# Hybrid retention/MLA/conformer kernel: start-up and input-norm sums moved, padded rope keys for attention, first and last convolution columns in two partial sums, new pacing

A Trainium2 kernel in Tile, reviewed for correctness before it was run.

## The reference

~~~python
import jax, jax.numpy as jnp
from jax import lax
import numpy as np
D_MODEL = 2048
BATCH = 1
SEQ = 256
DEPTH = 2
N_RET_HEADS = 8
RET_HEAD_DIM = 128
RET_WIDTH = N_RET_HEADS * RET_HEAD_DIM
N_MLA_HEADS = 8
MLA_NOPE_DIM = 128
MLA_ROPE_DIM = 64
MLA_QK_DIM = MLA_NOPE_DIM + MLA_ROPE_DIM
MLA_V_DIM = 128
MLA_Q_RANK = 512
MLA_KV_RANK = 512
MLA_WIDTH = N_MLA_HEADS * MLA_V_DIM
MIX_WIDTH_A = RET_WIDTH + MLA_WIDTH
SPLIT_A = (RET_WIDTH, 2 * RET_WIDTH, 3 * RET_WIDTH,
           3 * RET_WIDTH + MLA_Q_RANK,
           3 * RET_WIDTH + MLA_Q_RANK + MLA_KV_RANK,
           3 * RET_WIDTH + MLA_Q_RANK + MLA_KV_RANK + MLA_ROPE_DIM)
IN_WIDTH_A = SPLIT_A[-1] + MIX_WIDTH_A
CONV_WIDTH = D_MODEL
CONV_KERNEL = 31
IN_WIDTH_C = 3 * CONV_WIDTH
CHUNK = 128
Q_BLOCK = 128
ROPE_BASE = 10000.0
EPS = 1e-6
N_EVEN = (DEPTH + 1) // 2
N_ODD = DEPTH // 2
kernel_name = 'hybrid_retention_mla_conformer'
def rms_norm(x, g):
    xf = x.astype(jnp.float32)
    y = xf * lax.rsqrt(jnp.mean(xf * xf, axis=-1, keepdims=True) + EPS)
    return (y * g.astype(jnp.float32)).astype(x.dtype)
def layer_norm(x, g, b):
    xf = x.astype(jnp.float32)
    mu = jnp.mean(xf, axis=-1, keepdims=True)
    xc = xf - mu
    y = xc * lax.rsqrt(jnp.mean(xc * xc, axis=-1, keepdims=True) + EPS)
    return (y * g.astype(jnp.float32) + b.astype(jnp.float32)).astype(x.dtype)
def rope(x, pos):
    d = x.shape[-1]
    inv = ROPE_BASE ** (-jnp.arange(0, d, 2, dtype=jnp.float32) / d)
    ang = pos.astype(jnp.float32)[..., None] * inv
    cos = jnp.cos(ang)[:, :, None, :]
    sin = jnp.sin(ang)[:, :, None, :]
    xf = x.astype(jnp.float32)
    x1, x2 = xf[..., : d // 2], xf[..., d // 2:]
    out = jnp.concatenate([x1 * cos - x2 * sin, x2 * cos + x1 * sin], axis=-1)
    return out.astype(x.dtype)
def retention_chunkwise(q, k, v):
    f32 = jnp.float32
    B, S, H, dk = q.shape
    dv = v.shape[-1]
    nc = S // CHUNK
    log_g = jnp.log1p(-(2.0 ** (-5.0 - jnp.arange(H, dtype=f32))))
    qc = q.astype(f32).reshape(B, nc, CHUNK, H, dk)
    kc = k.astype(f32).reshape(B, nc, CHUNK, H, dk) * (dk ** -0.5)
    vc = v.astype(f32).reshape(B, nc, CHUNK, H, dv)
    idx = jnp.arange(CHUNK, dtype=f32)
    rel = idx[:, None] - idx[None, :]
    causal = rel >= 0
    dmask = jnp.where(causal[None], jnp.exp(log_g[:, None, None] * jnp.where(causal, rel, 0.0)[None]), 0.0)
    scores = jnp.einsum('bnihd,bnjhd->bnhij', qc, kc) * dmask
    inner = jnp.einsum('bnhij,bnjhe->bnihe', scores, vc)
    to_end = jnp.exp(log_g[None, :] * (CHUNK - 1.0 - idx)[:, None])
    kv = jnp.einsum('bnjhd,jh,bnjhe->bnhde', kc, to_end, vc)
    chunk_decay = jnp.exp(log_g * CHUNK)[None, :, None, None]
    def step(state, kv_n):
        return chunk_decay * state + kv_n, state
    _, prev = lax.scan(step, jnp.zeros((B, H, dk, dv), f32), jnp.moveaxis(kv, 1, 0))
    prev = jnp.moveaxis(prev, 0, 1)
    from_start = jnp.exp(log_g[None, :] * (idx + 1.0)[:, None])
    cross = jnp.einsum('bnihd,ih,bnhde->bnihe', qc, from_start, prev)
    return (inner + cross).reshape(B, S, H, dv)
def causal_attention_blocked(q, k, v):
    f32 = jnp.float32
    B, S, H, d = q.shape
    dv = v.shape[-1]
    nb = S // Q_BLOCK
    scale = d ** -0.5
    kf = k.astype(f32)
    vf = v.astype(f32)
    qb = jnp.moveaxis(q.astype(f32).reshape(B, nb, Q_BLOCK, H, d), 1, 0)
    key_pos = jnp.arange(S)
    neg = jnp.finfo(f32).min
    def one_block(args):
        q_blk, bi = args
        s = jnp.einsum('bqhd,bkhd->bhqk', q_blk, kf) * scale
        q_pos = bi * Q_BLOCK + jnp.arange(Q_BLOCK)
        s = jnp.where((key_pos[None, :] <= q_pos[:, None])[None, None], s, neg)
        p = jax.nn.softmax(s, axis=-1)
        return jnp.einsum('bhqk,bkhe->bqhe', p, vf)
    out = lax.map(one_block, (qb, jnp.arange(nb)))
    return jnp.moveaxis(out, 0, 1).reshape(B, S, H, dv)
def layer_retention_mla(x, pos, norm_g, w_in, q_a_norm_g, w_q_b, kv_a_norm_g, w_kv_b,
                        q_norm_g, k_norm_g, ret_norm_g, w_out):
    B, S, _ = x.shape
    h = rms_norm(x, norm_g)
    proj = h @ w_in
    rq, rk, rv, cq, ckv, krope, gate = jnp.split(proj, list(SPLIT_A), axis=-1)
    rq = rope(rq.reshape(B, S, N_RET_HEADS, RET_HEAD_DIM), pos)
    rk = rope(rk.reshape(B, S, N_RET_HEADS, RET_HEAD_DIM), pos)
    rv = rv.reshape(B, S, N_RET_HEADS, RET_HEAD_DIM)
    ret = retention_chunkwise(rq, rk, rv)
    ret = rms_norm(ret, ret_norm_g.reshape(N_RET_HEADS, RET_HEAD_DIM)).reshape(B, S, RET_WIDTH)
    q = (rms_norm(cq, q_a_norm_g) @ w_q_b).reshape(B, S, N_MLA_HEADS, MLA_QK_DIM)
    kv = (rms_norm(ckv, kv_a_norm_g) @ w_kv_b).reshape(B, S, N_MLA_HEADS, MLA_NOPE_DIM + MLA_V_DIM)
    k_nope, v = kv[..., :MLA_NOPE_DIM], kv[..., MLA_NOPE_DIM:]
    k_rope = jnp.broadcast_to(krope[:, :, None, :], (B, S, N_MLA_HEADS, MLA_ROPE_DIM))
    k = jnp.concatenate([k_nope, k_rope], axis=-1)
    q = rms_norm(q, q_norm_g)
    k = rms_norm(k, k_norm_g)
    q = jnp.concatenate([q[..., :MLA_NOPE_DIM], rope(q[..., MLA_NOPE_DIM:], pos)], axis=-1)
    k = jnp.concatenate([k[..., :MLA_NOPE_DIM], rope(k[..., MLA_NOPE_DIM:], pos)], axis=-1)
    att = causal_attention_blocked(q, k, v).reshape(B, S, MLA_WIDTH)
    mix = jnp.concatenate([ret, att], axis=-1).astype(x.dtype) * jax.nn.silu(gate)
    return x + mix @ w_out
def layer_conformer_conv(x, norm_g, w_in, conv_w, conv_b, ln_g, ln_b, w_out):
    h = rms_norm(x, norm_g)
    a, b, gate = jnp.split(h @ w_in, 3, axis=-1)
    u = a * jax.nn.sigmoid(b)
    u = lax.conv_general_dilated(
        u, conv_w[:, None, :].astype(u.dtype), window_strides=(1,),
        padding=[(CONV_KERNEL - 1, 0)], dimension_numbers=('NWC', 'WIO', 'NWC'),
        feature_group_count=CONV_WIDTH) + conv_b
    u = jax.nn.silu(layer_norm(u, ln_g, ln_b))
    return x + (u * jax.nn.silu(gate)) @ w_out
def setup_inputs(seed: int = 0) -> dict:
    key = jax.random.key(seed)
    ks = jax.random.split(key, 24)
    f32 = jnp.float32
    def nrm(k, shape, scale):
        return jax.random.normal(k, shape, f32) * scale
    def gain(k, shape):
        return 1.0 + 0.02 * jax.random.normal(k, shape, f32)
    x = jax.random.normal(ks[0], (BATCH, SEQ, D_MODEL), f32)
    offs = jax.random.randint(ks[1], (BATCH, 1), 0, 1024, dtype=jnp.int32)
    positions = offs + jnp.arange(SEQ, dtype=jnp.int32)[None, :]
    E, O = N_EVEN, N_ODD
    return {
        'x': x,
        'positions': positions,
        'a_norm_g': gain(ks[2], (E, D_MODEL)),
        'a_w_in': nrm(ks[3], (E, D_MODEL, IN_WIDTH_A), D_MODEL ** -0.5),
        'a_q_a_norm_g': gain(ks[4], (E, MLA_Q_RANK)),
        'a_w_q_b': nrm(ks[5], (E, MLA_Q_RANK, N_MLA_HEADS * MLA_QK_DIM), MLA_Q_RANK ** -0.5),
        'a_kv_a_norm_g': gain(ks[6], (E, MLA_KV_RANK)),
        'a_w_kv_b': nrm(ks[7], (E, MLA_KV_RANK, N_MLA_HEADS * (MLA_NOPE_DIM + MLA_V_DIM)), MLA_KV_RANK ** -0.5),
        'a_q_norm_g': gain(ks[8], (E, MLA_QK_DIM)),
        'a_k_norm_g': gain(ks[9], (E, MLA_QK_DIM)),
        'a_ret_norm_g': gain(ks[10], (E, RET_WIDTH)),
        'a_w_out': nrm(ks[11], (E, MIX_WIDTH_A, D_MODEL), MIX_WIDTH_A ** -0.5),
        'c_norm_g': gain(ks[12], (O, D_MODEL)),
        'c_w_in': nrm(ks[13], (O, D_MODEL, IN_WIDTH_C), D_MODEL ** -0.5),
        'c_conv_w': nrm(ks[14], (O, CONV_KERNEL, CONV_WIDTH), CONV_KERNEL ** -0.5),
        'c_conv_b': 0.02 * jax.random.normal(ks[15], (O, CONV_WIDTH), f32),
        'c_ln_g': gain(ks[16], (O, CONV_WIDTH)),
        'c_ln_b': 0.02 * jax.random.normal(ks[17], (O, CONV_WIDTH), f32),
        'c_w_out': nrm(ks[18], (O, CONV_WIDTH, D_MODEL), CONV_WIDTH ** -0.5),
    }
def reference(x, positions, a_norm_g, a_w_in, a_q_a_norm_g, a_w_q_b, a_kv_a_norm_g, a_w_kv_b,
              a_q_norm_g, a_k_norm_g, a_ret_norm_g, a_w_out,
              c_norm_g, c_w_in, c_conv_w, c_conv_b, c_ln_g, c_ln_b, c_w_out):
    for layer in range(DEPTH):
        i = layer // 2
        if layer % 2 == 0:
            x = layer_retention_mla(x, positions, a_norm_g[i], a_w_in[i], a_q_a_norm_g[i], a_w_q_b[i],
                                    a_kv_a_norm_g[i], a_w_kv_b[i], a_q_norm_g[i], a_k_norm_g[i],
                                    a_ret_norm_g[i], a_w_out[i])
        else:
            x = layer_conformer_conv(x, c_norm_g[i], c_w_in[i], c_conv_w[i], c_conv_b[i],
                                     c_ln_g[i], c_ln_b[i], c_w_out[i])
    return x
_drawn_inputs = setup_inputs
def setup_inputs(seed=0):
    import zlib
    import numpy as np
    out = dict(_drawn_inputs(seed))
    spreads = {}
    factors = {'a_norm_g': 3.225,
     'a_q_a_norm_g': 8.0,
     'a_kv_a_norm_g': 8.0,
     'a_q_norm_g': 8.0,
     'a_k_norm_g': 8.0,
     'a_ret_norm_g': 20.629,
     'c_norm_g': 6.096,
     'c_conv_b': 11.728,
     'c_ln_g': 26.868,
     'c_ln_b': 26.642}
    for name, (base, spread) in spreads.items():
        noise = np.random.default_rng([zlib.crc32(name.encode()), seed]).standard_normal(out[name].shape)
        drawn = base * np.exp(spread * noise) if base else spread * noise
        out[name] = __import__('jax').numpy.asarray(drawn.astype(out[name].dtype))
    for name, factor in factors.items():
        out[name] = (out[name] * factor).astype(out[name].dtype)
    return out
~~~

## The kernel before

This version passed the check below.

Parts that the change does not touch are left out, as marked.

~~~python
from contextlib import ExitStack
import concourse.bass as bass
import concourse.bacc as bacc
import concourse.tile as tile
from concourse import mybir
F32 = mybir.dt.float32
F32R = mybir.dt.float32r
I32 = mybir.dt.int32
AF = mybir.ActivationFunctionType
ALU = mybir.AluOpType
AX = mybir.AxisListType
PSUM = bass.MemoryType.PSUM
P = 128
T = 256
D = 2048
KT = D // P
EPS = 1e-6
HEADS = 8
NOPE = 128
ROPE = 64
QK = NOPE + ROPE
SCALE = QK ** -0.5
TAPS = 31
RVC = 272
TAP_US = 0.396
TICK_US = 2.7
X1_US = 5.0
LN_LAG = 2.5
WARM = 9
ENG = {mybir.EngineType.PE, mybir.EngineType.Activation, mybir.EngineType.DVE}
MAGIC = 12582912.0
TWO_PI = 6.283185307179586
C1 = 6.28125
C2 = 0.0019340515136718750
C3 = TWO_PI - C1 - C2
HALF_PI = 1.5707963267948966
PI_LO = 3.1415925
CA = dict(g=0, invp=16, sgn=17, inv=18)
CA_N = 18 + 32
CB = dict(qa=0, kva=4, ret=8, qn=16, kn=17, cg=18, cb=34, lg=50, lb=66, qr=82, kr=146, cw=210)
CB_1 = 210
CB_N = CB_1 + KT * TAPS
def body(ctx, tc, a):
    nc = tc.nc
    act = nc.scalar.activation
    V = nc.vector
    G = nc.gpsimd
    wpool = ctx.enter_context(tc.tile_pool(name="wpool", bufs=1))
    spool = ctx.enter_context(tc.tile_pool(name="spool", bufs=1))
    cpool = ctx.enter_context(tc.tile_pool(name="cpool", bufs=1))
    tpool = ctx.enter_context(tc.tile_pool(name="tpool", bufs=6))
    mpool = ctx.enter_context(tc.tile_pool(name="mpool", bufs=2))
    psm = ctx.enter_context(tc.tile_pool(name="psm", bufs=4, space=PSUM))
    psx = ctx.enter_context(tc.tile_pool(name="psx", bufs=4, space=PSUM))
# ... lines 55 to 58 left out
    def slot(i, dt=F32):
        return spool.tile([P, 2048], dt, tag=f"s{i}", name=nm(f"s{i}"))
    def tmp(dt=F32):
        return tpool.tile([P, 512], dt, tag="t", name=nm("t"))
    def small(n=16):
        return mpool.tile([P, n], F32, tag=f"m{n}", name=nm("m"), bufs=8)
    def mmps():
        return psm.tile([P, 512], F32, tag="mm", name=nm("mm"))
    def auxps():
        return psx.tile([P, 512], F32, tag="aux", name=nm("aux"))
    def ts(out, in0, s1, s2, op0, op1, eng=None):
        (eng or V).tensor_scalar(out=out, in0=in0, scalar1=s1, scalar2=s2, op0=op0, op1=op1)
    def tt(out, in0, in1, op, eng=None):
        (eng or V).tensor_tensor(out=out, in0=in0, in1=in1, op=op)
    def stt(out, in0, s, in1, op0, op1):
        V.scalar_tensor_tensor(out=out, in0=in0, scalar=s, in1=in1, op0=op0, op1=op1)
    def two(ap):
# ... lines 76 to 79 left out
    due = []
    def later(n, fn):
        due.append((clock[0] + n, len(due), fn))
    conv_on = [None]
    lanes = [[], []]
    def tick(mid=False):
        clock[0] += 0.5
        if conv_on[0] and not mid:
            conv_on[0]()
        while True:
# ... lines 90 to 94 left out
            e[2]()
    def seq(start, steps, per=1):
        for i, f in enumerate(steps):
            later(start + i // per, f)
# ... lines 99 to 102 left out
    class Stream:
# ... lines 104 to 113 left out
        def dma_to(self, u):
            while self.dma_n < min(u + 1, len(self.units)):
# ... lines 116 to 118 left out
                r = wpool.tile([P, n], F32, tag="raw", name=nm("raw"), bufs=3)
# ... lines 120 to 130 left out
        def hi_to(self, j):
            while self.hi_n < min(j + 1, 2 * len(self.units)):
# ... lines 133 to 135 left out
                hi = wpool.tile([P, n], F32R, tag="whi", name=nm("whi"), bufs=5)
# ... lines 137 to 139 left out
        def lo_to(self, j):
            while self.lo_n < min(j + 1, 2 * len(self.units)):
                u, h, n = self.part(self.lo_n)
                lo = wpool.tile([P, n], F32R, tag="wlo", name=nm("wlo"), bufs=4)
# ... lines 144 to 154 left out
    st = Stream()
    def mm3(ps, l, r, start, stop):
        (lh, ll), (rh, rl) = l, r
        mm = nc.tensor.matmul
        mm(ps, lh, rh, start=start, stop=False, skip_group_check=True)
        mm(ps, lh, rl, start=False, stop=False, skip_group_check=True)
        mm(ps, ll, rh, start=False, stop=stop, skip_group_check=True)
    def rs_chain(out, src, dim):
        n = out.shape[1]
        pn = out.shape[0]
        def t():
            return tmp()[:pn, :n] if n > 16 else small()[:pn, :n]
        v = t()
        ts(v, src, 1.0 / dim, EPS, ALU.mult, ALU.add)
        y = t()
        act(y, v, AF.Ln)
        act(y, y, AF.Exp, scale=-0.5)
        q = t()
        stt(q, y, -0.5, y, ALU.mult, ALU.mult)
        tt(q, q, v, ALU.mult)
        stt(out, q, 1.5, y, ALU.add, ALU.mult)
    u_cq = [st.add(a["w_first"][u], V) for u in range(8)]
    u_ckv = [st.add(a["w_in"][i], V) for i in range(4)]
    u_rv = [[st.add(a["w_rv"][2 * c + h], V) for h in range(2)] for c in range(4)]
    u_qk, u_b = {}, {}
    for h in range(HEADS):
        u_qk[h] = [st.add(a["w_in"][4 + 2 * h + i], V) for i in range(2)]
        if h < 7:
            u_b[h] = st.add(a["w_qb"][h] if h < 3 else a["w_kvb"][(2, 3, 0, 1)[h - 3]], V)
    u_gate = [st.add(a["w_in"][20 + i], V) for i in range(16)]
    u_out = [st.add(a["w_out"][i], V) for i in range(16)]
    u_ab = [st.add(a["c_in"][i], V if i < 2 else G) for i in range(32)]
    u_cg = [st.add(a["c_in"][32 + i], G) for i in range(16)]
    u_co1 = [st.add(a["c_out1"][i], V) for i in range(8)]
    u_co2 = [st.add(a["c_out2"][i], V) for i in range(8)]
    ca = cpool.tile([P, CA_N], F32, name="ca")
    cb = cpool.tile([P, CB_N], F32, name="cb")
    ident = cpool.tile([P, P], F32, name="ident")
    amask = cpool.tile([P, T], F32, name="amask")
    ones = cpool.tile([P, P], F32, name="ones")
    posi = slot(11, I32)
    G.memset(ones[:, :], 1.0)
    ones_r = cpool.tile([P, P], F32R, name="ones_r")
    nc.scalar.preload_act_table_set("silu_and_others")
    act(ones_r[:, :], ones[:, :], AF.Copy)
    warm = auxps()
    for _ in range(WARM):
        nc.tensor.matmul(warm[:, 0:P], ones[:, :], ones[:, :], start=True, stop=True)
    nc.sync.dma_start(ca[:, :], a["ca"])
    xr = [slot(0), slot(1)]
    xh = [slot(2, F32R), slot(3, F32R)]
    xl = [slot(4, F32R), slot(5, F32R)]
    def kk(tiles, k):
        return tiles[k // 8][:, (k % 8) * T:(k % 8 + 1) * T]
    dmask = slot(10)
    def x_load(q):
        nc.sync.dma_start(xr[q // 4][:, (q % 4) * 512:(q % 4 + 1) * 512], a["x"][:, q * 512:(q + 1) * 512])
    def consts(what):
        if what == 0:
            nc.sync.dma_start(posi[:, 0:T + 2], a["pos"])
            nc.sync.dma_start(cb[:, 0:CB_1], a["cb"][:, 0:CB_1])
        elif what == 1:
            nc.sync.dma_start(dmask[:, :], a["dmask"])
        elif what == 2:
            nc.sync.dma_start(ident[:, :], a["ident"])
            nc.sync.dma_start(amask[:, :], a["amask"])
        else:
            nc.sync.dma_start(cb[:, CB_1:CB_N], a["cb"][:, CB_1:CB_N])
    def x_first():
        for k in range(2):
            nc.sync.dma_start(xr[0][:, k * T:(k + 1) * T], a["x"][:, k * T:(k + 1) * T])
            if k == 0:
                st.first()
    st.before[u_cq[0]] = [x_first]
    for q in range(1, 8):
        st.before[u_cq[q]] = [lambda q=q: x_load(q)]
    st.before[u_ckv[0]] = [lambda: consts(0)]
    st.before[u_rv[2][0]] = [lambda: consts(1)]
    st.before[u_rv[3][0]] = [lambda: consts(2)]
    st.before[u_rv[3][1]] = [lambda: consts(3)]
    sq = slot(6)
    def x_split(q):
        st.dma_to(q)
        for k in range(2 * q, 2 * q + 2):
            g = ca[:, k:k + 1]
            act(kk(xh, k), kk(xr, k), AF.Copy, scale=g)
            stt(kk(xl, k), kk(xr, k), g, kk(xh, k).bitcast(F32), ALU.mult, ALU.subtract)
            if k < 2:
                st.hi_to(k)
                st.lo_to(k)
        xq = xr[q // 4][:, (q % 4) * 512:(q % 4 + 1) * 512]
        if q == 0:
            tt(sq[:, 0:512], xq, xq, ALU.mult, G)
        else:
            tt(sq[:, 512:1024], xq, xq, ALU.mult, G)
            tt(sq[:, 0:512], sq[:, 0:512], sq[:, 512:1024], ALU.add, G)
        if q == 7:
            tt(sq[:, 0:256], sq[:, 0:256], sq[:, 256:512], ALU.add, G)
    R = cpool.tile([P, T], F32, tag="R", name="R")
    e0 = cpool.tile([P, 1280], F32, tag="e", name="e0")
    Rt = cpool.tile([P, 2], F32, name="Rt")
    def token_cols(dst, acc, dim):
        ps = auxps()
        for t in range(2):
            nc.tensor.matmul(ps[:, t:t + 1], acc[:, t * P:(t + 1) * P], ones[:, 0:1], start=True, stop=True)
        rs_chain(dst, ps[:, 0:2], dim)
    def bcast_rs(dst, acc, dim):
        n = dst.shape[1]
        ps = auxps()
        nc.tensor.matmul(ps[:, :n], ones[:, :], acc, start=True, stop=True)
        rs_chain(dst, ps[:, :n], dim)
    def kgroup(units, ncols, nk, rhs, hook=None, bank=mmps):
        banks = [bank() for _ in range(ncols // 2)]
        total = len(units) * nk
        k = 0
        for u in units:
            for h in range(2):
                if hook:
                    hook(k)
                hi, lo = st.half(u, h)
                for i in range(nk // 2):
                    for c in range(ncols):
                        o = (i * ncols + c) * P
                        mm3(banks[c // 2][:, (c % 2) * T:(c % 2 + 1) * T],
                            (hi[:, o:o + P], lo[:, o:o + P]), rhs(k),
                            k == 0 and c % 2 == 0, k == total - 1)
                    k += 1
        return banks
    def pair(us, rhs):
        ps = mmps()
        for k in range(KT):
            if k % 4 == 0:
                hi, lo = st.half(us[k // 8], k // 4 % 2)
            elif k % 4 == 2:
                tick(True)
            for c in range(2):
                w = slice((k % 4 * 2 + c) * P, (k % 4 * 2 + c + 1) * P)
                mm3(ps[:, c * T:(c + 1) * T], (hi[:, w], lo[:, w]), rhs(k), k == 0 and c == 0, k == KT - 1)
        return ps
    def xrhs(k):
        return kk(xh, k), kk(xl, k)
    ch = slot(7, F32R)
    cl = slot(8, F32R)
    rc = cpool.tile([P, 4], F32, name="rc")
    cosR, sinR = e0[:, 0:T], e0[:, T:2 * T]
    rt = e0[:, 512:1024].rearrange("p (w t s d) -> p w t s d", w=2, t=2, s=2)
    krope = e0[:, 1024:1152].rearrange("p (t d) -> p t d", t=2)
    kbase = e0[:, 1152:1280].rearrange("p (t d) -> p t d", t=2)
    x_split(0)
    x_split(1)
    st.hi_to(3)
    st.lo_to(2)
    def first_hook(k):
        if k % 2 == 0 and k // 2 + 2 < 8:
            x_split(k // 2 + 2)
    cq = kgroup(u_cq, 4, 2, xrhs, first_hook)
    craw = []
    def latent(banks, which):
        base = 1024 * which
        c = craw[0]
        sums = []
        def scale():
            for b in range(2):
                tt(two(c[:, base + 512 * b:base + 512 * b + 512]), two(banks[b][:, :]), both(R[:, :]), ALU.mult)
        def squares():
            s = tmp()
            s2 = tmp()
            act(s[:, :], c[:, base:base + 512], AF.Square)
            act(s2[:, :], c[:, base + 512:base + 1024], AF.Square)
            sums.extend([s, s2])
        def add():
            s, s2 = sums
            tt(s[:, :], s[:, :], s2[:, :], ALU.add)
            tt(s[:, 0:T], s[:, 0:T], s[:, T:512], ALU.add)
        def split(i):
            g = cb[:, CB["qa"] + 4 * which + i:CB["qa"] + 4 * which + i + 1]
            sl = slice(base + i * T, base + (i + 1) * T)
            act(ch[:, sl], c[:, sl], AF.Copy, scale=g)
            stt(cl[:, sl], c[:, sl], g, ch[:, sl].bitcast(F32), ALU.mult, ALU.subtract)
        steps = [scale, squares, add] + [lambda i=i: (split(i), split(i + 1)) for i in (0, 2)]
        seq(0, steps)
        later(6, lambda: token_cols(rc[:, 2 * which:2 * which + 2], sums[0], 512))
    NA = T + 64
    ang = slot(13)
    n_ = ang[:, 2 * NA:4 * NA]
    red = ang[:, 4 * NA:6 * NA]
    def angle_a():
        posf = tmp()
        V.tensor_copy(posf[:, 0:T + 2], posi[:, 0:T + 2])
        V.tensor_scalar(out=ang[:, 0:T], in0=posf[:, 0:T], scalar1=ca[:, CA["invp"]:CA["invp"] + 1], scalar2=None, op0=ALU.mult)
        for t in range(2):
            V.tensor_scalar(out=ang[:, T + 32 * t:T + 32 * t + 32], in0=ca[:, CA["inv"]:CA["inv"] + 32],
                            scalar1=posf[:, T + t:T + t + 1], scalar2=None, op0=ALU.mult)
    def angle_b():
        ts(n_[:, 0:NA], ang[:, 0:NA], 1.0 / TWO_PI, MAGIC, ALU.mult, ALU.add)
        ts(n_[:, NA:2 * NA], ang[:, 0:NA], 1.0 / TWO_PI, 0.25, ALU.mult, ALU.add)
        V.tensor_scalar(out=n_[:, NA:2 * NA], in0=n_[:, NA:2 * NA], scalar1=MAGIC, scalar2=None, op0=ALU.add)
        V.tensor_scalar(out=n_, in0=n_, scalar1=MAGIC, scalar2=None, op0=ALU.subtract)
    def angle_c():
        for i in range(2):
            stt(red[:, i * NA:(i + 1) * NA], n_[:, i * NA:(i + 1) * NA], -C1, ang[:, 0:NA], ALU.mult, ALU.add)
    def angle_d():
        stt(red, n_, -C2, red, ALU.mult, ALU.add)
        stt(red, n_, -C3, red, ALU.mult, ALU.add)
    def angle_e():
        V.tensor_scalar(out=red[:, NA:2 * NA], in0=red[:, NA:2 * NA], scalar1=HALF_PI, scalar2=None, op0=ALU.add)
# ... lines 361 to 364 left out
    def rope_tables():
        tt(cosR, cos[:, 0:T], R[:, :], ALU.mult)
        stt(sinR, sin[:, 0:T], ca[:, CA["sgn"]:CA["sgn"] + 1], R[:, :], ALU.mult, ALU.mult)
        for w in range(2):
            g = cb[:, CB["qr"] + 64 * w:CB["qr"] + 64 * w + 64]
            for t in range(2):
                c32, s32 = cos[:, T + 32 * t:T + 32 * t + 32], sin[:, T + 32 * t:T + 32 * t + 32]
                tt(two(rt[:, w, t, 0, :]), two(g), both(c32), ALU.mult)
                stt(rt[:, w, t, 1, 0:32], g[:, 32:64], -1.0, s32, ALU.mult, ALU.mult)
                tt(rt[:, w, t, 1, 32:64], g[:, 0:32], s32, ALU.mult)
    def lnexp():
        nc.scalar.preload_act_table_set("natural_log_exp_and_others")
    def norm_x():
        lnexp()
        bcast_rs(R[:, :], sq[:, 0:T], D)
        token_cols(Rt[:, :], sq, D)
        craw.append(slot(6))
        latent(cq, 0)
    later(2, norm_x)
    seq(12, [angle_a, angle_b, angle_c, angle_d, angle_e])
    later(19, rope_tables)
    ckv = [pair(u_ckv[0:2], xrhs), pair(u_ckv[2:4], xrhs)]
    latent(ckv, 1)
    vret = slot(9)
    for c in range(4):
        pst = [mmps(), mmps()]
        for uh in range(2):
            for h in range(2):
                hi, lo = st.half(u_rv[c][uh], h)
                for i in range(4):
                    k = uh * 8 + h * 4 + i
                    w = slice(i * RVC, (i + 1) * RVC)
                    rh, rl = xrhs(k)
                    for t in range(2):
                        tk = slice(t * P, (t + 1) * P)
                        mm3(pst[t][:, :RVC], (rh[:, tk], rl[:, tk]), (hi[:, w], lo[:, w]), k == 0, k == KT - 1)
        for t in range(2):
            n = RVC if c < 3 else 208
            act(vret[:, t * 1024 + c * RVC:t * 1024 + c * RVC + n], pst[t][:, 0:n], AF.Copy, scale=Rt[:, t:t + 1])
            if c == 3:
                act(krope[:, t, :], pst[t][:, 208:272], AF.Copy, scale=Rt[:, t:t + 1])
    ksq = cpool.tile([P, 2], F32, name="ksq")
    for t in range(2):
        m = tmp()
        act(m[:, 128:192], krope[:, t, :], AF.Square, accum_out=ksq[:, t:t + 1])
        tt(m[:, 0:64], krope[:, t, :], rt[:, 1, t, 0, :], ALU.mult)
        tt(m[:, 64:96], krope[:, t, 32:64], rt[:, 1, t, 1, 0:32], ALU.mult)
# ... lines 412 to 415 left out
    def ret_rope(h, ps):
        m1 = ring[:, (h % 2) * 512:(h % 2) * 512 + 512]
        m2 = tmp()
        tt(two(m1), two(ps[:, :]), both(cosR), ALU.mult)
        tt(two(m2[64:128, :]), two(ps[0:64, :]), both(sinR[0:64, :]), ALU.mult)
# ... lines 421 to 423 left out
    def ret_scores(h, m1):
        sps = auxps()
        nc.tensor.matmul(sps[:, 0:T], m1[:, T:T + P], m1[:, 0:T], start=True, stop=True)
        nc.tensor.matmul(sps[:, T:T + P], m1[:, T + P:2 * T], m1[:, P:T], start=True, stop=True)
        s = ring[:, 1024 + (h % 2) * 512:1024 + (h % 2) * 512 + 384]
        tt(s[:, 0:T], sps[:, 0:T], dmask[:, h * T:(h + 1) * T], ALU.mult)
        tt(s[:, T:T + P], sps[:, T:T + P], dmask[:, h * T:h * T + P], ALU.mult)
        later(3, lambda: ret_out(h, s))
    rbank = [None]
    def ret_out(h, s):
# ... lines 434 to 436 left out
        o = (h % 2) * T
        nc.tensor.matmul(rps[:, o:o + T], vret[:, h * P:(h + 1) * P], s[:, 0:T], start=True, stop=False)
        nc.tensor.matmul(rps[:, o + P:o + T], vret[:, 1024 + h * P:1024 + (h + 1) * P], s[:, T:T + P], start=False, stop=True)
        if h % 2 == 1:
            sqr, hi, lo = tmp(), tmp(F32R), tmp(F32R)
            act(sqr[:, :], rps[:, :], AF.Square)
            act(hi[:, :], sqr[:, :], AF.Copy)
            tt(lo[:, :], sqr[:, :], hi[:, :].bitcast(F32), ALU.subtract)
            later(1.5, lambda: ret_norm(h - 1, rps, hi, lo))
    def ret_norm(h0, rps, hi, lo):
        rr = tmp()
        ps = auxps()
        nc.tensor.matmul(ps[:, :], ones_r[:, :], hi[:, :], start=True, stop=False)
        nc.tensor.matmul(ps[:, :], ones_r[:, :], lo[:, :], start=False, stop=True)
        rs_chain(rr[:, :], ps[:, :], P)
        for i in range(2):
            h = h0 + i
            stt(retn[:, h * T:(h + 1) * T], rps[:, i * T:(i + 1) * T], cb[:, CB["ret"] + h:CB["ret"] + h + 1],
                rr[:, i * T:(i + 1) * T], ALU.mult, ALU.mult)
    vm = slot(11)
    qkr = slot(12)
    qT = slot(14)
    kT = []
    rT = slot(6)
    def bproj(u, base):
        pst = [mmps(), mmps()]
        for h in range(2):
            hi, lo = st.half(u, h)
            for i in range(2):
                k = 2 * h + i
                w = slice(i * 512, (i + 1) * 512)
                for t in range(2):
                    sl = slice(base + k * T + t * P, base + k * T + (t + 1) * P)
                    mm3(pst[t][:, :], (ch[:, sl], cl[:, sl]), (hi[:, w], lo[:, w]), k == 0, k == 3)
        return pst
    def evac_tok(dst, off, pst, which):
        for t in range(2):
            o = t * 1024 + off if which != 2 else t * 512
            r = rc[:, 2 * (which == 1) + t:2 * (which == 1) + t + 1]
            act(dst[:, o:o + 512], pst[t][:, :], AF.Copy, scale=r)
    def head_norm(which, t, nope):
        n0 = nope[:, t * 1024:(t + 1) * 1024]
        out = qkr[:, 1024 * which + t * 512:1024 * which + (t + 1) * 512]
        o3 = out.rearrange("p (h d) -> p h d", h=8)
        ssum = small()
# ... lines 482 to 484 left out
        def sums():
            for b in range(2):
                m = tmp()
                act(m[:, :], n0[:, b * 512:(b + 1) * 512], AF.Square)
                V.tensor_reduce(out=ssum[:, 4 * b:4 * b + 4], in_=m[:, :].rearrange("p (h d) -> p h d", h=4), axis=AX.X, op=ALU.add)
            if which == 0:
                m = tmp()
                act(m[:, :], out, AF.Square)
                V.tensor_reduce(out=ssum[:, 8:16], in_=m[:, :].rearrange("p (h d) -> p h d", h=8), axis=AX.X, op=ALU.add)
        def chain():
            if which == 0:
                tt(ssum[:, 0:8], ssum[:, 0:8], ssum[:, 8:16], ALU.add)
            else:
                V.tensor_scalar(out=ssum[:, 0:8], in0=ssum[:, 0:8], scalar1=ksq[:, t:t + 1], scalar2=None, op0=ALU.add)
            rs_chain(r[:, 0:8], ssum[:, 0:8], QK)
        def scale():
            n3 = n0.rearrange("p (h d) -> p h d", h=8)
            tt(n3, n3, per_head(r[:, 0:8], NOPE), ALU.mult)
            if which == 0:
                tt(o3, o3, per_head(r[:, 0:8], ROPE), ALU.mult)
            else:
                tt(o3, both(kbase[:, t, :], 8), per_head(r[:, 0:8], ROPE), ALU.mult)
        def rotate():
            m1 = tmp()
            m2 = tmp()
            a3 = m1[:, :].rearrange("p (h d) -> p h d", h=8)
            b3 = m2[:, :].rearrange("p (h d) -> p h d", h=8)
# ... lines 512 to 514 left out
            tt(out, m1[:, :], m2[:, :], ALU.add)
        return [sums, chain, scale] + ([rotate] if which == 0 else [])
    def transpose_nope(which, dst, nope, hp):
        ps = auxps()
        for i in range(2):
            for t in range(2):
                o = t * 1024 + (2 * hp + i) * P
                nc.tensor.transpose(ps[:, i * T + t * P:i * T + (t + 1) * P], nope[:, o:o + P], ident[:, :])
        act(dst[:, hp * 512:(hp + 1) * 512], ps[:, :], AF.Copy, scale=cb[:, CB["qn"] + which:CB["qn"] + which + 1])
    def transpose_rope(which, pp):
        ps = auxps()
        for i in range(2):
            for t in range(2):
                o = 1024 * which + t * 512 + (2 * pp + i) * P
                nc.tensor.transpose(ps[:, i * T + t * P:i * T + (t + 1) * P], qkr[:, o:o + P], ident[:, :])
        act(rT[:, 1024 * which + pp * 512:1024 * which + (pp + 1) * 512], ps[:, :], AF.Copy)
    def heads_to_features(which, dst, nope):
        steps = [f for t in range(2) for f in head_norm(which, t, nope)]
        seq(1, steps)
        lag = 3 + len(steps)
        for hp in range(4):
            later(lag + hp // 2, lambda hp=hp: transpose_nope(which, dst, nope, hp))
        for pp in range(2):
            later(lag + 2, lambda pp=pp: transpose_rope(which, pp))
    nope = slot(0)
    for h in range(HEADS):
        m1 = ret_rope(h, pair(u_qk[h], xrhs))
        later(4, lambda h=h, m1=m1: ret_scores(h, m1))
        if h < 3:
            pst = bproj(u_b[h], 0)
            if h < 2:
                evac_tok(nope, h * 512, pst, 0)
            else:
                evac_tok(qkr, 0, pst, 2)
                heads_to_features(0, qT, nope)
        elif h < 7:
            pst = bproj(u_b[h], 1024)
            if h < 5:
                evac_tok(vm, (h - 3) * 512, pst, 1)
            else:
                if h == 5:
                    nope = slot(0)
                evac_tok(nope, (h - 5) * 512, pst, 1)
                if h == 6:
                    kT.append(slot(7))
                    heads_to_features(1, kT[0], nope)
    att = []
    asl = []
    def att_scores(h):
        sps = auxps()
        rb = (h % 2) * 64
        ro = (h // 2) * T
        qn = qT[:, h * T:(h + 1) * T]
        kn = kT[0][:, h * T:(h + 1) * T]
        qr = rT[rb:rb + 64, ro:ro + T]
        kr = rT[rb:rb + 64, 1024 + ro:1024 + ro + T]
        mm = nc.tensor.matmul
        mm(sps[:, 0:P], qn[:, 0:P], kn[:, 0:P], start=True, stop=False)
        mm(sps[:, 0:P], qr[:, 0:P], kr[:, 0:P], start=False, stop=True)
        mm(sps[:, P:384], qn[:, P:T], kn, start=True, stop=False)
        mm(sps[:, P:384], qr[:, P:T], kr, start=False, stop=True)
        s = asl[0][:, (h % 3) * 384:(h % 3 + 1) * 384]
        mx = small()
        cols = [(0, P), (P, 384)]
        for t in range(2):
            c0, c1 = cols[t]
            V.tensor_tensor_reduce(out=s[:, c0:c1], in0=sps[:, c0:c1], in1=amask[:, T - (c1 - c0):T], scale=1.0, scalar=-3.0e38,
                                   op0=ALU.add, op1=ALU.max, accum_out=mx[:, t:t + 1])
        V.tensor_scalar(out=mx[:, 2:4], in0=mx[:, 0:2], scalar1=-SCALE, scalar2=None, op0=ALU.mult)
        for t in range(2):
            c0, c1 = cols[t]
            act(s[:, c0:c1], s[:, c0:c1], AF.Exp, bias=mx[:, 2 + t:3 + t], scale=SCALE, accum_out=mx[:, 4 + t:5 + t])
        later(1, lambda: att_scale(h, s, mx, cols))
    def att_scale(h, s, mx, cols):
        V.reciprocal(mx[:, 6:8], mx[:, 4:6])
        for t in range(2):
            c0, c1 = cols[t]
            V.tensor_scalar(out=s[:, c0:c1], in0=s[:, c0:c1], scalar1=mx[:, 6 + t:7 + t], scalar2=None, op0=ALU.mult)
        later(2, lambda: att_transpose(h, s))
    def att_transpose(h, s):
        pt = auxps()
        for i in range(3):
            nc.tensor.transpose(pt[:, i * P:(i + 1) * P], s[:, i * P:(i + 1) * P], ident[:, :])
        pT = asl[0][:, 1152 + (h % 2) * 384:1152 + (h % 2 + 1) * 384]
        act(pT, pt[:, 0:384], AF.Copy)
        later(2, lambda: att_out(h, pT))
    def att_out(h, pT):
        ops = auxps()
        nc.tensor.matmul(ops[:, 0:T], vm[:, h * P:(h + 1) * P], pT[:, 0:T], start=True, stop=False)
        nc.tensor.matmul(ops[:, P:T], vm[:, 1024 + h * P:1024 + (h + 1) * P], pT[:, T:384], start=False, stop=True)
        if h == 0:
            att.append(slot(1))
        act(att[0][:, h * T:(h + 1) * T], ops[:, 0:T], AF.Copy)
    ATT0 = 9
    LAST = ATT0 + 2 * HEADS - 1
    def att_start():
        asl.append(slot(10))
        for h in range(HEADS):
            later(2 * h, lambda h=h: att_scores(h))
        later(2 * HEADS - 1, mix_start)
        later(2 * HEADS + 4, att_end)
    gt = [slot(0), slot(8)]
    mh, ml, x1 = [], [], []
    state = dict(gates=0, limit=0, mixed=0)
    def mix_start():
        mh.append(slot(9, F32R))
        ml.append(slot(12, F32R))
        nc.scalar.preload_act_table_set("silu_and_others")
        state["limit"] = 4
        mix_next()
    def att_end():
        mh.append(slot(10, F32R))
        ml.append(slot(7, F32R))
        x1.extend([slot(14), slot(11)])
        for i in range(2):
            G.dma_start(x1[i][:, :], a["x"][:, i * 2048:(i + 1) * 2048])
        state["limit"] = 8
    def mix_next():
# ... lines 633 to 636 left out
        if state["mixed"] < 7:
            later(1, mix_next)
    def mix(k, n):
        src = retn if k < 8 else att[0]
        sl = slice((k % 8) * T, (k % 8 + n) * T)
        m = tmp()[:, 0:n * T]
        g = gt[k // 8][:, sl]
        act(g, g, AF.Silu)
        tt(m, src[:, sl], g, ALU.mult)
        act(mh[k // 8][:, sl], m, AF.Copy)
        tt(ml[k // 8][:, sl], m, mh[k // 8][:, sl].bitcast(F32), ALU.subtract)
    later(ATT0, att_start)
    for j in range(8):
        o = (j % 4) * 512
# ... lines 651 to 665 left out
    e1 = cpool.tile([P, 1280], F32, tag="e", name="e1")
    acc = e1[:, 0:512]
    R1 = cpool.tile([P, T], F32, tag="R", name="R1")
    def cg(k):
        return cb[:, CB["cg"] + k:CB["cg"] + k + 1]
    for j in range(8):
# ... lines 672 to 675 left out
        if j == 0:
            act(acc, xs, AF.Square)
        else:
            m = tmp()
            act(m[:, :], xs, AF.Square)
        for k in (2 * j, 2 * j + 1):
            act(kk(yh, k), kk(x1, k), AF.Copy, scale=cg(k))
        if j > 0:
            tt(acc, acc, m[:, :], ALU.add)
        if j == 7:
            tt(acc[:, 0:T], acc[:, 0:T], acc[:, T:512], ALU.add)
        for k in (2 * j, 2 * j + 1):
            stt(kk(yl, k), kk(x1, k), cg(k), kk(yh, k).bitcast(F32), ALU.mult, ALU.subtract)
    def norm_x1():
        lnexp()
        spend(X1_US)
        bcast_rs(R1[:, :], acc[:, 0:T], D)
        nc.scalar.preload_act_table_set("sigmoid_and_others")
    def yrhs(k):
        return kk(yh, k), kk(yl, k)
    UP = TAPS - 1 + T
    upt = [slot(13), slot(9), slot(10)]
    def upad(c, lo, n):
        o = (c % 7) * UP + lo
        return upt[c // 7][:, o:o + n]
    for c in range(16):
        G.memset(upad(c, 0, TAPS - 1), 0.0)
    dd = [slot(0), slot(8)]
    accs = {}
    budget = [0.0]
    def spend(us):
        budget[0] -= us
    def conv_ops(c):
        w = CB["cw"] + c * TAPS
        d = accs[c][:, 0:T]
        def init():
            act(d, upad(c, TAPS - 1, T), AF.Identity, bias=cb[:, CB["cb"] + c:CB["cb"] + c + 1],
                scale=cb[:, w + TAPS - 1:w + TAPS])
        def tap(i):
            return lambda: stt(d, upad(c, i, T), cb[:, w + i:w + i + 1], d, ALU.mult, ALU.add)
        return [init] + [tap(i) for i in range(TAPS - 1)] + [lambda: conv_fin(c)]
    turn = [0]
    def drain():
        while budget[0] > 0 and any(lanes):
            k = turn[0] if lanes[turn[0]] else 1 - turn[0]
            turn[0] = 1 - k
            op = lanes[k].pop(0)
            op()
            spend(TAP_US if all(lanes) else 0.53)
    def pace():
        budget[0] = min(budget[0] + TICK_US, TICK_US)
        drain()
    K = e1[:, 1024:1280]
    sums = e1[:, 512:1024]
    run = mmps()
    def ds(c):
        return kk(dd, c)
    def centre(c, src):
        tt(ds(c), src, K, ALU.subtract)
        spend(0.36)
        if c < 14:
            later(2, lambda: centre_sq(c))
        else:
            centre_sq(c)
    def centre_sq(c):
        if c == 0:
            act(run[:, T:512], ds(c), AF.Square)
            V.tensor_copy(run[:, 0:T], ds(c))
        else:
            m = tmp()
            act(m[:, 0:T], ds(c), AF.Square)
            if c < 15:
                later(1, lambda: centre_add(c, m))
            else:
                centre_add(c, m)
    def centre_add(c, m):
        dst = sums if c == 15 else run
        tt(dst[:, 0:T], run[:, 0:T], ds(c), ALU.add)
        tt(dst[:, T:512], run[:, T:512], m[:, 0:T], ALU.add)
        spend(0.67)
        if c == 15:
            lnexp()
            held.append([])
            later(LN_LAG, norm_conv)
    def shift():
        m = tmp()
        tt(m[:, 0:T], ds(0), ds(1), ALU.add)
        tt(m[:, T:512], ds(2), ds(3), ALU.add)
# ... lines 764 to 779 left out
    def norm_conv():
# ... lines 781 to 787 left out
        ls = cpool.tile([P, T], F32, tag="R", name="ls")
# ... lines 789 to 819 left out
    def z_step():
        if z_todo and z_todo[0][0] <= gates[0]:
            z_todo.pop(0)[1]()
            return True
        return False
    def z_tick():
        for _ in range(2):
            z_step()
        if z_todo:
            later(1, z_tick)
    def z_need(k):
        while len(z_todo) > max(0, 24 - (1 + 3 * (k // 2 + 1))) and z_step():
            pass
    def conv_fin(c):
        ps = accs[c]
        if c < 4:
            later(1, lambda: act(ds(c), ps[:, 0:T], AF.Copy))
            if c == 3:
                later(2, shift)
        else:
            centre_when(c, ps)
    def centre_when(c, ps):
        if done4[0]:
            centre(c, ps[:, 0:T])
        else:
            later(1, lambda: centre_when(c, ps))
    def norm_cols(ps):
        tt(two(ps[:, :]), two(ps[:, :]), both(R1[:, :]), ALU.mult)
        spend(0.6)
    def glu(c, ps):
        sg = tmp()
        norm_cols(ps)
        act(sg[:, 0:T], ps[:, T:512], AF.Sigmoid)
        def f():
            tt(upad(c, TAPS - 1, T), ps[:, 0:T], sg[:, 0:T], ALU.mult)
            conv_add(c)
        later(1, f)
    def conv_add(c):
        accs[c] = auxps()
        lanes[c % 2].extend(conv_ops(c))
        spend(0.36)
    later(2, norm_x1)
    conv_on[0] = pace
    for c in range(16):
        glu(c, pair(u_ab[2 * c:2 * c + 2], yrhs))
    cgt = [slot(6), slot(1)]
    for j in range(8):
        ps = pair(u_cg[2 * j:2 * j + 2], yrhs)
        o = (j % 4) * 512
        norm_cols(ps)
        def gate(j=j, ps=ps, o=o):
            act(cgt[j // 4][:, o:o + 512], ps[:, :], AF.Silu)
            gates[0] = j + 1
            z_step()
        if held and not ln_done[0]:
            held[0].append(gate)
        else:
            gate()
    while not ln_done[0]:
        clock[0] = int(clock[0]) + 0.5
        tick()
# ... lines 881 to 884 left out
    def store(j, ps, n):
        for i in range(n):
# ... lines 887 to 889 left out
            tt(xs, ps[:, i * w:(i + 1) * w], xs, ALU.add)
            nc.sync.dma_start(a["out"][:, j * 512 + i * w:j * 512 + (i + 1) * w], xs)
    banks = kgroup(u_co1, 8, 2, zrhs, bank=auxps)
    for j in range(4):
        store(j, banks[j], 1)
    for j in range(4):
        store(4 + j, pair(u_co2[2 * j:2 * j + 2], zrhs), 2 if j == 3 else 1)
def layout(i):
    import numpy as np
    f = np.float32
    A = lambda n: np.asarray(i[n])
# ... lines 901 to 957 left out
def kernel(**inputs):
# ... lines 959 to 964 left out
    for name, v in arrays.items():
        t = nc.dram_tensor(f"in_{name}", v.shape, mybir.dt.from_np(v.dtype), kind="ExternalInput").ap()
        feeds[f"in_{name}"] = v
        aps[name] = t
    aps["out"] = nc.dram_tensor("out0", (P, KT * T), F32, kind="ExternalOutput").ap()
# ... lines 970 to 977 left out
~~~

## The change

The version shortens the critical stretches of the two-layer kernel. The input's sum of squares moves from GpSimd to ScalarE and VectorE and is accumulated in the early columns of `e0`. The `ca` load goes to the scalar queue, and the first k-step of `kgroup` issues its high-weight products before the low-weight ones. Rope keys are stored per head, zero-padded to 128 partitions, so that the score matmuls use full-height operands. Convolution columns 0 and 15 run as two interleaved partial sums, which shortens the dependent tap chain at both ends, and the pacing constant rises to match.

~~~diff
--- before.py
+++ after.py
@@ -22,9 +22,9 @@
 SCALE = QK ** -0.5
 TAPS = 31
 RVC = 272
 TAP_US = 0.396
-TICK_US = 2.7
+TICK_US = 2.88
 X1_US = 5.0
 LN_LAG = 2.5
 WARM = 9
 ENG = {mybir.EngineType.PE, mybir.EngineType.Activation, mybir.EngineType.DVE}
@@ -194,14 +194,14 @@
     ones = cpool.tile([P, P], F32, name="ones")
     posi = slot(11, I32)
     G.memset(ones[:, :], 1.0)
     ones_r = cpool.tile([P, P], F32R, name="ones_r")
+    nc.scalar.dma_start(ca[:, :], a["ca"])
     nc.scalar.preload_act_table_set("silu_and_others")
     act(ones_r[:, :], ones[:, :], AF.Copy)
     warm = auxps()
     for _ in range(WARM):
         nc.tensor.matmul(warm[:, 0:P], ones[:, :], ones[:, :], start=True, stop=True)
-    nc.sync.dma_start(ca[:, :], a["ca"])
     xr = [slot(0), slot(1)]
     xh = [slot(2, F32R), slot(3, F32R)]
     xl = [slot(4, F32R), slot(5, F32R)]
     def kk(tiles, k):
@@ -231,9 +231,8 @@
     st.before[u_ckv[0]] = [lambda: consts(0)]
     st.before[u_rv[2][0]] = [lambda: consts(1)]
     st.before[u_rv[3][0]] = [lambda: consts(2)]
     st.before[u_rv[3][1]] = [lambda: consts(3)]
-    sq = slot(6)
     def x_split(q):
         st.dma_to(q)
         for k in range(2 * q, 2 * q + 2):
             g = ca[:, k:k + 1]
@@ -241,19 +240,25 @@
             stt(kk(xl, k), kk(xr, k), g, kk(xh, k).bitcast(F32), ALU.mult, ALU.subtract)
             if k < 2:
                 st.hi_to(k)
                 st.lo_to(k)
-        xq = xr[q // 4][:, (q % 4) * 512:(q % 4 + 1) * 512]
-        if q == 0:
-            tt(sq[:, 0:512], xq, xq, ALU.mult, G)
-        else:
-            tt(sq[:, 512:1024], xq, xq, ALU.mult, G)
-            tt(sq[:, 0:512], sq[:, 0:512], sq[:, 512:1024], ALU.add, G)
-        if q == 7:
-            tt(sq[:, 0:256], sq[:, 0:256], sq[:, 256:512], ALU.add, G)
     R = cpool.tile([P, T], F32, tag="R", name="R")
     e0 = cpool.tile([P, 1280], F32, tag="e", name="e0")
     Rt = cpool.tile([P, 2], F32, name="Rt")
+    sq = e0[:, 0:512]
+    sqm = {}
+    def x_square(q):
+        xq = xr[q // 4][:, (q % 4) * 512:(q % 4 + 1) * 512]
+        if q == 0:
+            act(sq, xq, AF.Square)
+        else:
+            m = sqm[q] = tmp()
+            act(m[:, :], xq, AF.Square)
+        if q > 1:
+            tt(sq, sq, sqm[q - 1][:, :], ALU.add)
+    def x_total():
+        tt(sq, sq, sqm[7][:, :], ALU.add)
+        tt(sq[:, 0:T], sq[:, 0:T], sq[:, T:512], ALU.add)
     def token_cols(dst, acc, dim):
         ps = auxps()
         for t in range(2):
             nc.tensor.matmul(ps[:, t:t + 1], acc[:, t * P:(t + 1) * P], ones[:, 0:1], start=True, stop=True)
@@ -272,13 +277,21 @@
                 if hook:
                     hook(k)
                 hi, lo = st.half(u, h)
                 for i in range(nk // 2):
+                    r = rhs(k)
+                    cols = []
                     for c in range(ncols):
                         o = (i * ncols + c) * P
-                        mm3(banks[c // 2][:, (c % 2) * T:(c % 2 + 1) * T],
-                            (hi[:, o:o + P], lo[:, o:o + P]), rhs(k),
-                            k == 0 and c % 2 == 0, k == total - 1)
+                        ps = banks[c // 2][:, (c % 2) * T:(c % 2 + 1) * T]
+                        if k > 0:
+                            mm3(ps, (hi[:, o:o + P], lo[:, o:o + P]), r, False, k == total - 1)
+                            continue
+                        for n in range(2):
+                            nc.tensor.matmul(ps, hi[:, o:o + P], r[n], start=c % 2 == 0 and n == 0, stop=False, skip_group_check=True)
+                        cols.append((ps, lo[:, o:o + P]))
+                    for ps, wl in cols:
+                        nc.tensor.matmul(ps, wl, r[0], start=False, stop=False, skip_group_check=True)
                     k += 1
         return banks
     def pair(us, rhs):
         ps = mmps()
@@ -304,8 +317,10 @@
     x_split(1)
     st.hi_to(3)
     st.lo_to(2)
     def first_hook(k):
+        if k > 10:
+            x_square(k - 11)
         if k % 2 == 0 and k // 2 + 2 < 8:
             x_split(k // 2 + 2)
     cq = kgroup(u_cq, 4, 2, xrhs, first_hook)
     craw = []
@@ -376,12 +391,13 @@
         nc.scalar.preload_act_table_set("natural_log_exp_and_others")
     def norm_x():
         lnexp()
         bcast_rs(R[:, :], sq[:, 0:T], D)
-        token_cols(Rt[:, :], sq, D)
+        token_cols(Rt[:, :], sq[:, 0:T], D)
         craw.append(slot(6))
         latent(cq, 0)
-    later(2, norm_x)
+    seq(0, [lambda q=q: x_square(q) for q in range(5, 8)] + [x_total], 2)
+    later(5, norm_x)
     seq(12, [angle_a, angle_b, angle_c, angle_d, angle_e])
     later(19, rope_tables)
     ckv = [pair(u_ckv[0:2], xrhs), pair(u_ckv[2:4], xrhs)]
     latent(ckv, 1)
@@ -457,8 +473,12 @@
     qkr = slot(12)
     qT = slot(14)
     kT = []
     rT = slot(6)
+    gt = []
+    def krz(h):
+        t = rT if h < 4 else gt[-1]
+        return t[:, 1024 + (h % 4) * T:1024 + (h % 4 + 1) * T]
     def bproj(u, base):
         pst = [mmps(), mmps()]
         for h in range(2):
             hi, lo = st.half(u, h)
@@ -526,9 +546,15 @@
         for i in range(2):
             for t in range(2):
                 o = 1024 * which + t * 512 + (2 * pp + i) * P
                 nc.tensor.transpose(ps[:, i * T + t * P:i * T + (t + 1) * P], qkr[:, o:o + P], ident[:, :])
-        act(rT[:, 1024 * which + pp * 512:1024 * which + (pp + 1) * 512], ps[:, :], AF.Copy)
+        if which == 0:
+            act(rT[:, pp * 512:(pp + 1) * 512], ps[:, :], AF.Copy)
+            return
+        for i in range(2):
+            for b in range(2):
+                h = 4 * pp + 2 * i + b
+                act(krz(h)[64 * b:64 * b + 64, :], ps[64 * b:64 * b + 64, i * T:(i + 1) * T], AF.Copy)
     def heads_to_features(which, dst, nope):
         steps = [f for t in range(2) for f in head_norm(which, t, nope)]
         seq(1, steps)
         lag = 3 + len(steps)
@@ -556,19 +582,22 @@
                     nope = slot(0)
                 evac_tok(nope, (h - 5) * 512, pst, 1)
                 if h == 6:
                     kT.append(slot(7))
+                    gt.append(slot(8))
+                    for i in range(HEADS):
+                        b = 1 - i % 2
+                        G.memset(krz(i)[64 * b:64 * b + 64, :], 0.0)
                     heads_to_features(1, kT[0], nope)
     att = []
     asl = []
     def att_scores(h):
         sps = auxps()
-        rb = (h % 2) * 64
         ro = (h // 2) * T
         qn = qT[:, h * T:(h + 1) * T]
         kn = kT[0][:, h * T:(h + 1) * T]
-        qr = rT[rb:rb + 64, ro:ro + T]
-        kr = rT[rb:rb + 64, 1024 + ro:1024 + ro + T]
+        qr = rT[:, ro:ro + T]
+        kr = krz(h)
         mm = nc.tensor.matmul
         mm(sps[:, 0:P], qn[:, 0:P], kn[:, 0:P], start=True, stop=False)
         mm(sps[:, 0:P], qr[:, 0:P], kr[:, 0:P], start=False, stop=True)
         mm(sps[:, P:384], qn[:, P:T], kn, start=True, stop=False)
@@ -612,9 +641,9 @@
         for h in range(HEADS):
             later(2 * h, lambda h=h: att_scores(h))
         later(2 * HEADS - 1, mix_start)
         later(2 * HEADS + 4, att_end)
-    gt = [slot(0), slot(8)]
+    gt.insert(0, slot(0))
     mh, ml, x1 = [], [], []
     state = dict(gates=0, limit=0, mixed=0)
     def mix_start():
         mh.append(slot(9, F32R))
@@ -706,23 +735,48 @@
     def spend(us):
         budget[0] -= us
     def conv_ops(c):
         w = CB["cw"] + c * TAPS
-        d = accs[c][:, 0:T]
+        d, d2 = accs[c][:, 0:T], accs[c][:, T:512]
+        def first(acc, i, bias):
+            if bias:
+                act(acc, upad(c, i, T), AF.Identity, bias=cb[:, CB["cb"] + c:CB["cb"] + c + 1], scale=cb[:, w + i:w + i + 1])
+            else:
+                act(acc, upad(c, i, T), AF.Copy, scale=cb[:, w + i:w + i + 1])
+        def tap(i, acc):
+            return lambda: stt(acc, upad(c, i, T), cb[:, w + i:w + i + 1], acc, ALU.mult, ALU.add)
+        if c not in (0, 15):
+            return [lambda: first(d, TAPS - 1, True)] + [tap(i, d) for i in range(TAPS - 1)] + [lambda: conv_fin(c)]
         def init():
-            act(d, upad(c, TAPS - 1, T), AF.Identity, bias=cb[:, CB["cb"] + c:CB["cb"] + c + 1],
-                scale=cb[:, w + TAPS - 1:w + TAPS])
-        def tap(i):
-            return lambda: stt(d, upad(c, i, T), cb[:, w + i:w + i + 1], d, ALU.mult, ALU.add)
-        return [init] + [tap(i) for i in range(TAPS - 1)] + [lambda: conv_fin(c)]
+            first(d, TAPS - 1, True)
+            first(d2, 14, False)
+        ops = [init]
+        for i in range(14):
+            ops.extend([tap(i, d), tap(15 + i, d2)])
+        if c == 0:
+            return ops + [tap(29, d2), lambda: later(1, conv_fin0)]
+        m = []
+        def half_out():
+            m.append(tmp())
+            act(m[0][:, 0:T], d, AF.Copy)
+        def half_shift():
+            tt(m[0][:, 0:T], m[0][:, 0:T], K, ALU.subtract)
+        def whole():
+            tt(ds(c), d2, m[0][:, 0:T], ALU.add)
+            centre_sq(c)
+        return ops[:-1] + [half_out, ops[-1], tap(29, d2), half_shift, whole]
+    def conv_fin0():
+        act(ds(0), accs[0][:, 0:T], AF.Copy)
+        tt(ds(0), accs[0][:, T:512], ds(0), ALU.add)
     turn = [0]
+    split = [False]
     def drain():
         while budget[0] > 0 and any(lanes):
             k = turn[0] if lanes[turn[0]] else 1 - turn[0]
             turn[0] = 1 - k
             op = lanes[k].pop(0)
             op()
-            spend(TAP_US if all(lanes) else 0.53)
+            spend(TAP_US if all(lanes) or split[0] else 0.53)
     def pace():
         budget[0] = min(budget[0] + TICK_US, TICK_US)
         drain()
     K = e1[:, 1024:1280]
@@ -855,8 +909,9 @@
             conv_add(c)
         later(1, f)
     def conv_add(c):
         accs[c] = auxps()
+        split[0] = c in (0, 15)
         lanes[c % 2].extend(conv_ops(c))
         spend(0.36)
     later(2, norm_x1)
     conv_on[0] = pace
~~~

## The check

The check is the build for the chip, then a run in the instruction-level simulator with its race detector on. The run must end, and the outputs must be finite and agree with the reference within bounds. The ways it can end:

A. it passes
B. a data race: two accesses to the same memory (SBUF, PSUM or DRAM) that nothing orders, a PSUM bank conflict among them
C. a semaphore race: a wait that different increments can meet, or an increment or clear that is not ordered with a wait and can change what the wait sees
D. deadlock or hang: instructions wait on each other for ever, whether the build finds the cycle, the simulator stops, or the run times out
E. NaN or inf turns up in an output or on the way
F. wrong values: finite, but they differ from the reference by more than the check allows
G. a read of memory that was never written or still holds another tile's data, or an access out of bounds
H. the build refuses the kernel: no space, an operand or instruction that the hardware rules do not allow, or a check of the builder such as low-precision accumulation
I. the chip stops the program with an error

## The review, before the run

**Sum of squares in `e0`.** `sq` overlaps `cosR` and `sinR`. `x_square(0..4)` runs from the hook at k = 11..15. `seq(0, ..., 2)` then places squares 5 and 6 at +0, and square 7 and `x_total` at +1. `norm_x` reads at +5 and `rope_tables` overwrites at +19. Every q is added once: q = 0 seeds, `sqm[q - 1]` is added for q > 1, and `x_total` adds `sqm[7]`. Few scratch tiles are live at once.

The two `ckv` pairs take eight units, so `craw[0]` exists when `latent(ckv, 1)` runs. The mm banks hold two `cq` and two `ckv` tiles. The `cq` tiles are freed by `scale` at +5, before `rv` needs more at +8.

**kgroup.** At k = 0 only the first matmul of each bank has start set. The odd column then finds cleared bits and overwrites, as the Trainium skill's page "PSUM — Partial Sum Buffer" describes. The low products follow without start. k > 0 is unchanged.

**Padded keys.** Head `4 * pp + 2 * i + b` has parity b. Its data fills partitions 64b..64b+63, and the memset with `b = 1 - i % 2` zeroes the other half, so nothing unwritten is read. `qr` holds two heads, and the foreign one meets zeros.

Heads 4–7 live in `gt[-1][:, 1024:2048]`. `gt.insert(0, slot(0))` keeps `gt[-1]` as the slot 8 tile. The old owner, `cl`, is last read by `bproj` at h = 6, before the memset.

The same columns receive gates j = 6 and 7. Counting from the end of head 7, `att_scores(7)` comes at 9 + 14 = 23. Gate j = 6 finishes its pair at 28. The reads therefore come first in program order and the write waits for them.

**Split convolution.** Taps 30 and 0–13 go to `d`; taps 14, 15–28 and 29 go to `d2`. That makes 31 taps, each used once, with the bias once. Each VectorE instruction has at most one PSUM input. ScalarE and VectorE share a bank here, but inside one tile, so accesses are ordered. For c = 15, `half_out` follows `tap(13, d)`, and `whole` forms d + d2 − K. `conv_fin0` fills `ds(0)` long before `shift`, which follows column 3.

**Least trusted place: column 15 against column 14.** `centre_add(15)` writes `sums` from `run`, so `centre_add(14)` must already have run. That add is deferred by `later(1, ...)`, and `tick` calls `pace` before the due list.

- Lane 0 has 31 + 7·32 = 255 operations; lane 1 has 7·32 + 33 = 257.
- Column 0 alone gets 8 + 7 + 7 + 6 = 28 pops before column 1 arrives. Lane 1 later runs alone for 6 + 5 + 4 = 15. After that neither lane empties.
- When `conv_fin(14)` pops, about 2 + 28 − 15 = 15 to 16 operations of column 15 remain.
- At best, 2.88 − 0.36 − 0.396 = 2.124 µs of budget is left: six pops, then seven in the next pace. That is 13, short of the final `whole`.

The order holds by two or three pops. Columns 12 and 13 have several more units.

**Pacing.** Column 15 now finishes around unit 88 instead of about 95, so `norm_conv` can fall before the last gate pairs. Its `ls` shares tag "R" with `R1`, so its first write waits for the last `norm_cols`. That operation depends only on its pair and on `R1`. Held gates need at most three mm banks, and `run` is free by then, so no cycle appears. Parts of `norm_conv` are not shown.

**Other checks.** `ca` on the scalar queue is a tracked load. Square, Copy and Identity need no special table: the Trainium skill's "ScalarE: Activation LUTs" says cheap functions fill the sets, and the earlier version already squares after a silu preload. In `kgroup`, `zrhs(k)` is now called once per k. Any `z_need` inside it still precedes the first use.

Chances: A 79%, B 2%, C 1%, D 5%, E 1%, F 7%, G 2%, H 3%, I 0%.

Forecast: A

## The result

The version deadlocked.

~~~text
DeadlockException: Deadlock detected!
Tile ls_8433 (needed by I-8442, InstTensorScalarPtr from kernel.py::74) is waiting for a slot of tag 'R' of pool 'cpool' (bufs=1); all of that tag's slots are held by R1_4087.
Tile raw_975_8546 (needed by I-8547, InstDMACopy from kernel.py::124) is waiting for a slot of tag 'raw' of pool 'wpool' (bufs=3); all of that tag's slots are held by raw_947_8306, raw_955_8382, raw_969_8473.
If the tiles on a line above must be live at the same time, raise bufs= for their tag or give some of them another tag.
  line 1025, in kernel: with tile.TileContext(nc) as tc:
~~~

## The repair

A later version passed the same check. Against the failing version:

~~~diff
--- before.py
+++ after.py
@@ -833,29 +833,29 @@
     gates = [0]
     def norm_conv():
         lps = auxps()
         nc.tensor.matmul(lps[:, 0:T], ones[:, :], sums[:, 0:T], start=True, stop=True)
         nc.tensor.matmul(lps[:, T:512], ones[:, :], sums[:, T:512], start=True, stop=True)
         mu = tmp()
         V.tensor_scalar(out=mu[:, 0:T], in0=lps[:, 0:T], scalar1=1.0 / D, scalar2=None, op0=ALU.mult)
         tt(mu[:, T:512], mu[:, 0:T], mu[:, 0:T], ALU.mult)
         stt(mu[:, T:512], mu[:, T:512], -float(D), lps[:, T:512], ALU.mult, ALU.add)
-        ls = cpool.tile([P, T], F32, tag="R", name="ls")
-        rs_chain(ls[:, :], mu[:, T:512], D)
+        ls = e1[:, 0:T]
+        rs_chain(ls, mu[:, T:512], D)
         nc.scalar.preload_act_table_set("silu_and_others")
         zh.extend([slot(12, F32R), slot(7, F32R)])
         zl.extend([slot(9, F32R), slot(10, F32R)])
         def pr(j):
             return dd[j // 4][:, (j % 4) * 512:(j % 4 + 1) * 512]
         def za(j):
             d = pr(j)
             tt(two(d), two(d), both(mu[:, 0:T]), ALU.subtract)
-            tt(two(d), two(d), both(ls[:, :]), ALU.mult)
+            tt(two(d), two(d), both(ls), ALU.mult)
             for k in (2 * j, 2 * j + 1):
                 act(ds(k), ds(k), AF.Silu, bias=cb[:, CB["lb"] + k:CB["lb"] + k + 1],
                     scale=cb[:, CB["lg"] + k:CB["lg"] + k + 1])
         def zb(j):
             d = pr(j)
             o = (j % 4) * 512
             tt(d, d, cgt[j // 4][:, o:o + 512], ALU.mult)
             act(zh[j // 4][:, o:o + 512], d, AF.Copy)
         def zc(j):
~~~

## Which parts matter

Each of these was run through the same check:

- only the part of the repair at lines 842 to 843 (from `ls = cpool.tile([P, T], F32, tag="R", name="ls")`) of the failing version: passed the check
- only the part of the repair at lines 852 to 852 (from `tt(two(d), two(d), both(ls[:, :]), ALU.mult)`) of the failing version: deadlocked, as before

## Why

**The tag.** `R1` is made by `R1 = cpool.tile([P, T], F32, tag="R", name="R1")`. `ls` is made inside `norm_conv` by `ls = cpool.tile([P, T], F32, tag="R", name="ls")`. The pool `cpool` has `bufs=1`, so the first write of `ls` must wait until every access to `R1` has been scheduled. The tool names that write as I-8442, an instruction from line 74, inside the `stt` helper. In `rs_chain`, `stt(out, q, 1.5, y, ALU.add, ALU.mult)` is the only line that writes `out`.

**Code order.** `R1` is written first, in `norm_x1`. `norm_cols` then reads it once per pair, for sixteen `glu` pairs and eight gate pairs, through `tt(two(ps[:, :]), two(ps[:, :]), both(R1[:, :]), ALU.mult)`. `norm_conv` is not placed after that loop by any shown line. It is started from the tick list by `later(LN_LAG, norm_conv)`, once column 15 has been added up. The pacing model therefore decides whether it lands before or after the last gate pair.

**What moved it.** The change makes column 15 finish earlier. `TICK_US` rises to 2.88, and because the taps of columns 0 and 15 now alternate between two partial sums, `split[0]` keeps the price of an operation at `TAP_US` instead of 0.53 when one lane runs alone on such a column. The inference is that `norm_conv` is now emitted while some gate pairs are still to come. The earlier version passed, which fits `ls` having come after the last `norm_cols` there. Neither position is printed.

**The cycle.** `ls` stands after `R1` in code, and, on that inference, at least one reader of `R1` stands after `ls`. The write of `ls` waits for that reader. Both are VectorE instructions, since `stt` and the default of `tt` use `V`, and the write comes first in code. If VectorE's order is kept there, the reader stands behind the write that waits for it.

**The second line of the message.** `raw_975_8546` comes after `ls` and after the three tiles that hold its slots. `raw_947_8306` and `raw_955_8382` carry lower numbers than `ls_8433`; `raw_969_8473` carries a higher one. A plausible reading is that this is backlog. With `norm_cols` stuck, product banks stay full, matmuls stop, split weights are not released, and raw tiles are not consumed. The message does not spell these links out.

**The repair.** `ls = e1[:, 0:T]` places the value in the old `acc` columns. Their last shown use is `bcast_rs(R1[:, :], acc[:, 0:T], D)`, the operation that produces `R1`. `sums` and `K` occupy columns 512 to 1279 of `e1`, so nothing live is overwritten in the shown code. The write now has no reason to wait for later readers of `R1`. This removes the false dependency and does not merely quiet the check.

The runs agree. Lines 842 to 843 alone passed; line 852 alone deadlocked. The change from `both(ls[:, :])` to `both(ls)` is only spelling. The passing run contains all the rest of the change, so the sum of squares, the padded keys and the arithmetic of the split columns are not at fault; the split columns' pacing may still be part of what moved `norm_conv`. A second slot or a separate tag for `ls`, as the message suggests, should serve the same purpose if SBUF has room for it; not run.

**Not settled.** No run isolates `TICK_US` from the split columns. It is not shown why the builder could not take the later `norm_cols` ahead of the `ls` write, since ready work may be reordered. The constant `ENG` lists VectorE, but its use lies in lines left out.

## On a chip

The build stopped with `DeadlockException`, so no finished program from this version reached a chip. If the same order were emitted by hand with a wait, it would hang: the Trainium skill's "PSUM — Partial Sum Buffer" says VectorE's queue is strict FIFO, so a write waiting for a later VectorE read never starts. This rests on that page and on the order inferred from the code.

## The review in hindsight

The review found the cause and then dismissed it. It wrote that "`ls` shares tag "R" with `R1`, so its first write waits for the last `norm_cols`", and that `norm_conv` "can fall before the last gate pairs". Both statements fit the tool's message.

The wrong step is "That operation depends only on its pair and on `R1`." It assumed without checking that a later `norm_cols` could be scheduled while the `ls` write stood waiting. The shown code gave reason to doubt this: `norm_cols` uses `tt` and `rs_chain` ends in `stt`, both on VectorE, with `ls` first in code. "Its pair" was also treated as free, though it needs raw, split and PSUM slots that other stalled work may hold. The review counted mm banks only ("so no cycle appears") and did not follow the raw weights.

Its detailed count went to columns 14 and 15, where the passing partial repair shows no fault. Its clearance of the padded keys and of the sum of squares agrees with that run too. D was given 5% although a one-slot tag with readers of the old tile after the first write of the new one had been written down.

## What to carry to other kernels

When a change shifts when deferred code is emitted, list every one-slot tag that code touches and ask whether the old tile still has readers later in code. If the new tile's first write and those readers are on the same engine, treat it as a likely deadlock until the readers are shown to get past the write. Where a dead region of a live tile is at hand, using it instead of a shared tag removes the wait for the slot, as the repair here shows; check that nothing later still reads the old contents of that region.
